# A change to a kernel

A Trainium2 kernel in Tile. Each change is traced through the code before it is run; then its result is given, and at the end why.

## The inputs

From the reference program:

~~~python
D_MODEL = 1024
BATCH = 1
SEQ = 256
DEPTH = 1
PLE_DIM = 256
RMS_EPS = 1e-6
A_HEAD_DIM = 64
A_HEADS = D_MODEL // 128
A_WIDTH = A_HEADS * A_HEAD_DIM
MOBA_BLOCK = 256
MOBA_TOPK = 3
Q_CHUNK = 16
REL_BUCKETS = 32
REL_MAX_EXACT = REL_BUCKETS // 2
REL_MAX_DIST = 128
B_HEAD_DIM = 64
B_HEADS = D_MODEL // 128
B_WIDTH = B_HEADS * B_HEAD_DIM
DECAY_RANK = 64
ICLR_RANK = 64
GN_EPS = 64e-5
A_COLS = 4 * A_WIDTH
RW_COLS = 4 * B_WIDTH + DECAY_RANK + ICLR_RANK
IN_COLS = A_COLS + RW_COLS + 2 * D_MODEL
DEPTH_2 = 2
MLA_HEADS = 4
QK_NOPE = 128
QK_ROPE = 64
V_HEAD = 128
Q_RANK = 384
KV_RANK = 256
ROPE_THETA = 10000.0
Q_BLOCK = 128
HG_HEADS = 4
HG_KEY = 128
HG_VAL = 128
HG_CHUNK = 64
MLA_WIDTH = MLA_HEADS * V_HEAD
HG_WIDTH = HG_HEADS * HG_VAL
HG_FDIM = HG_HEADS * HG_KEY
MIX_WIDTH = MLA_WIDTH + HG_WIDTH
IN_COLS_2 = Q_RANK + KV_RANK + QK_ROPE + 2 * HG_FDIM + 2 * HG_WIDTH
DENSE_FF = 2816
N_EXPERTS = 8
TOP_K = 2
EXPERT_FF = 3584
N_DENSE = (DEPTH_2 + 1) // 2
def setup_inputs(seed=0):
    out = dict(first_inputs(seed))
    for name, value in second_inputs(seed + 1).items():
        if name != "x":
            out[name + "_2"] = value
    return out
def setup_inputs(seed=0):
    import zlib
    import numpy as np
    out = dict(_drawn_inputs(seed))
    spreads = {}
    factors = {'ln_x_b': 2.746,
     'mix_norm_2': 3.002,
     'q_a_norm_2': 8.0,
     'kv_a_norm_2': 5.475,
     'hg_out_norm_2': 4.654,
     'ffn_norm_2': 8.0,
     'hg_lower_bounds_2': 3.458}
    for name, (base, spread) in spreads.items():
        noise = np.random.default_rng([zlib.crc32(name.encode()), seed]).standard_normal(out[name].shape)
        drawn = base * np.exp(spread * noise) if base else spread * noise
        out[name] = __import__('jax').numpy.asarray(drawn.astype(out[name].dtype))
    for name, factor in factors.items():
        out[name] = (out[name] * factor).astype(out[name].dtype)
    return out
~~~

## The kernel

This version passes the check below. Parts that the changes do not touch are left out, as marked.

~~~python
import functools
import math
from contextlib import ExitStack
import numpy as np
import concourse.bass as bass
import concourse.tile as tile
from concourse import mybir
from concourse._compat import with_exitstack
RANK = [0, 1, 5, 2, 6, 3, 7, 4]
FEW = 5
SLOTS = [128 if r < FEW else 64 for r in RANK]
def shape_constants():
# ... lines 13 to 15 left out
    ident = np.eye(128, dtype=f)
# ... lines 17 to 28 left out
    S, T = np.meshgrid(i, i, indexing="ij")
# ... lines 30 to 32 left out
    inv = (10000.0 ** (-np.arange(0, 64, 2) / 64.0)).astype(f)
# ... lines 34 to 51 left out
def layouts(inputs):
# ... lines 53 to 57 left out
    gu = np.stack([np.asarray(inputs[f"moe_w_{s}_2"])[0].reshape(8, 4, 2, 128, 7, 512) for s in ("gate", "up")], 1)
    out["moe_gu"] = np.ascontiguousarray(gu.transpose(0, 5, 2, 1, 4, 3, 6)).reshape(8, 7, 4, 2, 128, 1024)
    return out
def column_of(shapes, names):
    at, n = {}, 0
    for s in names:
        at[s] = n
# ... lines 65 to 73 left out
P, T = 128, 256
# ... lines 75 to 81 left out
EPS, EPSGN = 1e-6, 64e-5
class Builder:
    def __init__(self, ctx, tc, a):
        self.ctx, self.tc, self.nc, self.a = ctx, tc, tc.nc, a
        pool = lambda name, bufs, **k: ctx.enter_context(tc.tile_pool(name=name, bufs=bufs, **k))
        self.cp = pool("const", 1)
        self.wr = pool("weights", NR)
        self.ap = pool("acts", NA)
        self.sp = pool("small", 2)
        self.ps = pool("psum", 3, space=PSUM)
        self.dr = pool("scratch", 1, space=bass.MemoryType.DRAM)
        self.queue = []
        self.uid = 0
# ... lines 95 to 107 left out
    def half(self, s="h", n=64, dt=F32):
        t = self.ap.tile([P, 512], dt, tag="h", name=self.name(s), bufs=NH)
        return t.rearrange("p (i t) -> p i t", t=n)
    def small(self, n, s="s", bufs=None, dt=F32):
        return self.sp.tile([P, n], dt, tag=f"{s}{n}", name=self.name(s), bufs=bufs)
    def mm(self):
        return self.ps.tile([P, 512], F32, tag="mm", name=self.name("mm"))
    def sm(self):
        return self.ps.tile([P, 512], F32, tag="sm", name=self.name("sm"))
    def at(self):
        return self.ps.tile([P, 512], F32, tag="at", name=self.name("at"), bufs=2)
# ... lines 119 to 122 left out
    def after(self, line, gen, ahead=0):
# ... lines 124 to 126 left out
        return self.later(gen, ahead=ahead)
    def fill(self, n=1):
        for _ in range(n):
            for entry in list(self.queue):
                line, ahead = entry
# ... lines 132 to 147 left out
        for _ in gen:
            self.fill(per)
    def load_w(self, src, kc, n, spread=None, raw=None, ready=False):
# ... lines 151 to 165 left out
    def wsrc(self, w, r0, kc, c0, n):
        return w[r0:r0 + P * kc, c0:c0 + n].rearrange("(k p) n -> p k n", p=P)
    def pass3(self, out, wh, wl, xh, xl, first, last):
        mm = self.nc.tensor.matmul
        mm(out, wh, xh, start=first, stop=False)
        mm(out, wh, xl, start=False, stop=False)
        mm(out, wl, xh, start=False, stop=last)
    def span(self, x, kcs, w, c0, nts, bank, k0, kk, load=None, first=None, last=None):
        xh, xl = x
        gw = nts * P
        first = k0 == 0 if first is None else first
        last = k0 + kk == kcs if last is None else last
# ... lines 178 to 203 left out
    def dense_late(self, x, kcs, w, n, evac, wait=3, order=(0, 1)):
        half = kcs // 2
# ... lines 206 to 222 left out
    def dense_tok(self, x, kcs, w, c0, dst, rt):
        xh, xl = x
        mm = self.nc.tensor.matmul
        outs = [self.mm() for _ in range(2)]
        for k0 in range(0, kcs, 2):
            wh, wl = self.load_w(self.wsrc(w, k0 * P, 2, c0, 512), 2, 512)
# ... lines 229 to 239 left out
    def setup(self):
# ... lines 241 to 251 left out
        self.ident = cp.tile([P, P], F32, name="ident")
# ... lines 253 to 264 left out
        for i, (parts, _) in enumerate(groups):
# ... lines 266 to 269 left out
    def spread(self, inv, heads, width, bank=None):
# ... lines 271 to 283 left out
    def head_inv(self, sq, heads, width, scale, bias, newton=True, floor=None):
# ... lines 285 to 294 left out
        inv = self.small(16, "inv")[:, :2 * heads]
# ... lines 296 to 319 left out
    def split(self, parts, gain=None, s="x"):
        nc = self.nc
        hs, ls = [], []
        k0 = 0
# ... lines 324 to 354 left out
    ps = B.at()
    for _ in range(n):
        B.nc.tensor.matmul(ps[:, :r.shape[-1]], l, r, start=True, stop=True)
def warm(B, x, func):
    w = B.small(2, "warm")
    B.nc.scalar.activation(w[0:1, 0:1], x, AF.Square)
    B.nc.scalar.activation(w[0:1, 1:2], w[0:1, 0:1], func)
class Norm:
    def __init__(self, B, nfeat, s="rstd"):
        self.B, self.nfeat, self.s, self.acc = B, nfeat, s, [None] * len(nfeat)
    def add(self, x, i=0):
        B, nc = self.B, self.B.nc
# ... lines 367 to 375 left out
        B, nc, m, s = self.B, self.B.nc, len(self.nfeat), self.s
# ... lines 377 to 388 left out
class Normed:
    def __init__(self, B, X, gain):
        self.B, self.X, self.gain = B, X, gain
        self.h, self.l = [], []
        self.norm = Norm(B, [1024])
        self.x = (lambda k: self.h[k // 4][:, k % 4, :]), (lambda k: self.l[k // 4][:, k % 4, :])
    def pair(self, k0):
        return self.X[k0 // 4][:, k0 % 4:k0 % 4 + 2, :]
    def split(self, k0):
        B, nc = self.B, self.B.nc
# ... lines 399 to 416 left out
        B.nc.scalar.activation(t, y, AF.Tanh, scale=0.5)
        B.nc.vector.scalar_tensor_tensor(y, t, 1.0, y, op0=ALU.add, op1=ALU.mult)
AT1 = 300
KAPPA = math.exp(-0.5)
def residual_in(B):
    X = [B.act4("X"), B.act4("X")]
    def loads():
# ... lines 424 to 432 left out
    B.blk64, B.anti, B.llmask = t[:, 0:128], t[:, 128:256], t[:, 256:384]
    B.eye64 = t[:, 384:448]
    B.tm = [t[:, 448 + 64 * i:512 + 64 * i] for i in range(6)]
    B.tmt = [t2[:, i, :] for i in range(6)]
    B.ups = B.half("ups", 512)[:, 0, :]
# ... lines 438 to 446 left out
    ps = B.at()
# ... lines 448 to 451 left out
    B.strips = d
    yield
def attention(B, q, k, va, y):
    nc = B.nc
    for h in range(8):
        if h % 2 == 0:
            hank = B.half("hank", 256)
            d = B.strips
            src = bass.AP(tensor=d.tensor, offset=d.offset + h * 384, ap=[[1, 128], [384, 2], [1, 256]])
            nc.sync.dma_start(hank, src)
        hs = slice(64 * (h % 2), 64 * (h % 2) + 64)
        yield from softmax_pv(B, [(q[hs, h // 2, :], k[hs, h // 2, :])], (B.anti, hank[:, h % 2, :]),
                              [va[:, j, h * 64:(h + 1) * 64] for j in range(2)], hs, y[hs, h // 2, :], None)
def softmax_pv(B, qk, bias, vs, rows, out, causal, scale=1.0, bank=None):
    nc = B.nc
    bank = bank or B.at
    ps = bank()
# ... lines 469 to 494 left out
    pt = bank()
# ... lines 496 to 507 left out
def rwkv(B, R, K, V, wd, Y):
    nc, v = B.nc, B.v1
    mm = nc.tensor.matmul
# ... lines 511 to 530 left out
    inv = B.head_inv(sq, 8, 64, 1.0, None, floor=1e-24)
    yield
    for b, ps in enumerate(B.spread(inv, 8, 64)):
# ... lines 534 to 541 left out
    nc.scalar.activation(e1, cs, AF.Exp, scale=-KAPPA)
    nc.vector.tensor_sub(sig, cs, sig)
    e3 = sig
    nc.scalar.activation(e3, sig, AF.Exp, scale=-KAPPA)
    e2 = cs
    nc.scalar.activation(e2, cs, AF.Exp, scale=KAPPA)
# ... lines 548 to 574 left out
        ps = B.sm().rearrange("p (a t) -> p a t", t=T)
# ... lines 576 to 586 left out
        ps = B.sm().rearrange("p (a t) -> p a t", t=T)
# ... lines 588 to 591 left out
    inv = B.head_inv(sqt, 8, 64, 1.0 / 64, EPSGN)
    yield
    for b, ps in enumerate(B.spread(inv, 8, 64)):
# ... lines 595 to 600 left out
def rwkv_core(B, ar, bk, V, e1, Y):
    nc = B.nc
    mm = nc.tensor.matmul
# ... lines 604 to 612 left out
        ps = i8(B.sm())
# ... lines 614 to 616 left out
        ps = i8(B.sm())
# ... lines 618 to 642 left out
        ps = i8(B.sm())
# ... lines 644 to 669 left out
    X, W, G, N0, RW = (B.half(s) for s in ("X", "W", "G", "N0", "RW"))
# ... lines 671 to 673 left out
    ps = each(lambda o, i, h: mm(o, Tt[rows(h), i, :], X[rows(h), i, :], start=True, stop=True))
# ... lines 675 to 682 left out
    ps = each(lambda o, i, h: mm(o, W[rows(h), i, :], LM(i, h)[rows(h), 0:64], start=True, stop=True))
# ... lines 684 to 686 left out
    S = {1: iv(N0, 0)}
    for c in range(1, 3):
        ps = B.sm()[:, :P].rearrange("p (h t) -> p h t", t=64)
# ... lines 690 to 704 left out
def block1(B, start):
    nc, a, v = B.nc, B.a, B.v1
    w_in = a["w_in"][0]
    X, loads = residual_in(B)
# ... lines 709 to 727 left out
    wd = B.small(T, "wd", bufs=1)
# ... lines 729 to 745 left out
    B.later(rwkv(B, cr, ck, cv, wd, yb), ahead=AHEAD)
# ... lines 747 to 770 left out
        nc.scalar.activation(g, g, AF.Tanh, scale=0.5)
# ... lines 772 to 775 left out
        nc.vector.scalar_tensor_tensor(o, o, 1.0, ps, op0=ALU.add, op1=ALU.mult)
    def second(nt, n, ps):
        o = gb[nt // 4][:, nt % 4:nt % 4 + n, :]
        nc.vector.scalar_tensor_tensor(o, o, 1.0, ps, op0=ALU.add, op1=ALU.mult)
# ... lines 780 to 790 left out
    copy = lambda dst, s=1.0: (lambda nt, n, ps: nc.scalar.activation(dst[nt // 4][:, nt % 4:nt % 4 + n, :], ps, AF.Copy,
                                                                      scale=s))
    B.later(start)
    B.run(B.dense(ms, 8, a["w_out"][0], 0, 1024, copy(y, 0.25)))
    _, r = B.rstds([(y, 1024)], "rstd")[0]
    X, loads = residual_in(B)
    for _ in loads:
# ... lines 798 to 803 left out
    for kc in range(8):
# ... lines 805 to 808 left out
    hs = B.split(X, s="h")
    nxt = Normed(B, X, lambda k: B.v2("mix_norm_2", k))
    def ple(nt, n, ps):
        t = B.half("t", T)[:, :n, :]
        nc.scalar.activation(t, ps, AF.Tanh, scale=0.5)
# ... lines 814 to 823 left out
def start2(B):
# ... lines 825 to 827 left out
    B.swap, B.causal, rc = t[:, 0:128], t[:, 128:256], t[:, 896:898]
    B.hmask = [t[:, 256 + 128 * i:384 + 128 * i] for i in range(5)]
    lb = cp.tile([P, 8], F32, name="lb")
    B.lb, B.omlb = lb[:, 0:4], lb[:, 4:8]
    l0 = B.half("lbs", 512)[:, 0, 0:16]
    x0, x1 = B.v2("hg_lower_bounds_2", 0, 4), B.v2("hg_lower_bounds_2", 4, 4)
# ... lines 834 to 848 left out
    nc.sync.dma_start(pi_, bass.AP(tensor=pos.tensor, offset=pos.offset, ap=[[0, P], [1, T]]))
# ... lines 850 to 872 left out
    warm(B, B.cos[0:1, 0:1], AF.Sqrt)
def rope(B, x):
    nc = B.nc
    n = x.shape[1]
    ps = B.at()[:, :n * T].rearrange("p (n t) -> p n t", t=T)
    tmp = B.half("ropet", T)[:, :n, :]
    nc.tensor.matmul(ps, B.swap, x, start=True, stop=True)
# ... lines 880 to 882 left out
def hgrn_scores(B, l, q, z, A0, A1):
    nc = B.nc
    mm, V = nc.tensor.matmul, nc.vector
    k, g = B.tmp4("k"), B.tmp4("g")
    nc.scalar.activation(k, z, AF.Sigmoid, scale=-1.0)
# ... lines 888 to 891 left out
    if l:
        for h in range(4):
            V.tensor_scalar(z[:, h], z[:, h], B.omlb[:, h:h + 1], B.lb[:, h:h + 1], op0=ALU.mult, op1=ALU.add)
            nc.scalar.activation(k[:, h], k[:, h], AF.Copy, scale=B.omlb[:, h:h + 1])
# ... lines 896 to 899 left out
    for j in range(2):
        ps = B.sm().rearrange("p (h t) -> p h t", h=4)
        for h in range(4):
            mm(ps[:, h, :], tile(k, j)[:, h], tile(q, j)[:, h], start=True, stop=True)
        V.tensor_mul(dst[j], ps, B.ident[:, None, :].to_broadcast([P, 4, P]))
# ... lines 905 to 910 left out
    for lv in range(8):
        m = 1 << lv
        if lv == 7:
            ps = B.sm().rearrange("p (h t) -> p h t", h=4)
            for h in range(4):
                mm(ps[:, h, :], ke[:, h, 0:P], qe[:, h, P:], start=True, stop=True)
            nc.scalar.copy(A0[:, :, P:], ps)
            yield
            break
        ps = B.sm().rearrange("p (j h t) -> p j h t", j=2, h=4)
# ... lines 921 to 934 left out
        nxt = B.half("et", 512)[:, 0, :512 // m]
        V.tensor_mul(nxt, two[:, :, 0], two[:, :, 1])
        et = nxt
        yield
        for j in range(2):
# ... lines 940 to 944 left out
            else:
                for n in range(0, P, 2 * m):
                    nc.scalar.copy(dst[j][n:n + m, :, n + m:n + 2 * m], ps[n:n + m, j, :, :m])
        yield
def hgrn_out(B, l, A0, A1, iv, out):
    nc = B.nc
    mm = nc.tensor.matmul
    sq = B.tmp4("osq")
    for pair in range(2):
        s = slice(2 * pair, 2 * pair + 2)
        ps = B.sm().rearrange("p (h t) -> p h t", h=2)
# ... lines 956 to 962 left out
    inv = B.head_inv(sq, 4, 128, 1.0 / 128, EPS)
    yield
    for pair, ps in enumerate(B.spread(inv, 4, 128)):
        s = slice(2 * pair, 2 * pair + 2)
        nc.vector.tensor_mul(out[:, s], out[:, s], ps)
    yield
def mixer(B, l, X, N, done, ahead=lambda: None):
    nc, a, v = B.nc, B.a, B.v2
    mm = nc.tensor.matmul
# ... lines 972 to 978 left out
    A0, A1 = B.act("A0").rearrange("p (h t) -> p h t", h=4), B.half("A1", 128)
# ... lines 980 to 983 left out
    line = B.later(hgrn_scores(B, l, hq, hf, A0, A1), ahead=HAHEAD)
    cq, ckv = B.act4("cq"), B.act4("ckv")
    B.run(B.dense(xs, 8, w, 0, 384, plain(cq)), PER)
    def load_kv(k0, kk):
        def spread(r3, hi_, lo_):
            m = kk * 384
            h3, l3 = (t[:, :m].rearrange("p (k n) -> p k n", k=kk) for t in (hi_, lo_))
            for d, n, s in ((0, 320, 0), (320, 64, 256)):
                nc.scalar.copy(h3[:, :, d:d + n], r3[:, :, s:s + n])
                nc.vector.tensor_sub(l3[:, :, d:d + n], r3[:, :, s:s + n], h3[:, :, d:d + n].bitcast(F32))
            return h3, l3
        return B.load_w(B.wsrc(w, k0 * P, kk, 384, 320), kk, 320, spread)
    B.run(B.dense(xs, 8, w, 384, 384, plain(ckv), step=384, load=load_kv), PER)
    kpe = ckv[:, 2, :]
    cqs = B.split([cq[:, 0:3]], lambda k: v("q_a_norm_2", l * 3 + k), "cq")
    cks = B.split([ckv[:, 0:2]], lambda k: v("kv_a_norm_2", l * 2 + k), "ck")
    (_, rq), (rkt, rk) = B.rstds([([cq[:, 0:3]], 384), ([ckv[:, 0:2]], 256)], "rq")
    rope(B, ckv[:, 2:3, :])
    qn, qpe = B.act4("qn"), B.half("qpe", T)
    def load_q(k0, kk):
        def spread(r3, hi_, lo_):
            r4 = r3[:, 0, :].rearrange("p (h n) -> p h n", n=192)
            for s0, s1, d0 in ((0, 128, 0), (128, 192, 512)):
                h3, l3 = (t[:, d0:d0 + 4 * (s1 - s0)].rearrange("p (h n) -> p h n", h=4) for t in (hi_, lo_))
                nc.scalar.copy(h3, r4[:, :, s0:s1])
                nc.vector.tensor_sub(l3, r4[:, :, s0:s1], h3.bitcast(F32))
            return hi_[:, None, :768], lo_[:, None, :768]
        return B.load_w(B.wsrc(a["w_q_b_2"][l], k0 * P, 1, 0, 768), 1, 768, spread)
# ... lines 1012 to 1021 left out
    wkv = [B.load_w(B.wsrc(a["w_kv_b_2"][l], k * P, 1, 0, 1024), 1, 1024) for k in range(2)]
    xh, xl = cks
    banks = B.banks(4)
    for k in range(2):
        hv, lv = (x[:, 0, :] for x in wkv[k])
        for h in range(4):
            c = slice(h * 256, h * 256 + 128)
            B.pass3(banks[h // 2][:, h % 2, :], hv[:, c], lv[:, c], xh(k), xl(k), k == 0 and h % 2 == 0, k == 1 and h % 2 == 1)
# ... lines 1030 to 1032 left out
    outs = [B.mm() for _ in range(2)]
    for k in range(2):
        hv, lv = (x[:, 0, :].rearrange("p (h n) -> p h n", n=256)[:, :, 128:256] for x in wkv[k])
        for tt in range(2):
            ts = slice(tt * P, tt * P + P)
            mm(outs[tt], xh(k)[:, ts], hv, start=k == 0, stop=False)
            mm(outs[tt], xh(k)[:, ts], lv, start=False, stop=False)
            mm(outs[tt], xl(k)[:, ts], hv, start=False, stop=k == 1)
    for i in range(2):
        nc.scalar.activation(vt[:, i, :], outs[i], AF.Copy, scale=rkt[:, i:i + 1])
    B.fill(PER)
    B.run(B.dense(cqs, 3, None, 0, 768, qout, step=768, load=load_q), PER)
    ao = B.act4("ao")
    def head(h):
        hs = slice(64 * (h % 2), 64 * (h % 2) + 64)
        return softmax_pv(B, [(qn[:, h, :], kn[:, h, :]), (qpe[hs, h // 2, :], kpe[hs, :])], None,
                          [vt[:, j, h * P:(h + 1) * P] for j in range(2)], slice(0, P), ao[:, h, :], B.causal,
                          192 ** -0.5, (B.at, B.sm)[h // 2])
    def heads():
        yield from together(*(head(h) for h in range(4)))
        if l:
            warm(B, ao[0:1, 3, 0:1], AF.Sqrt)
    B.later(heads(), ahead=AHEAD)
    oh, ol = B.act4("oh", F32R), B.act4("ol", F32R)
    def gate(nt, n, ps):
        while line:
            B.fill()
        s = slice(nt, nt + n)
# ... lines 1061 to 1063 left out
        nc.scalar.copy(oh[:, s], ro[:, s])
        nc.vector.tensor_sub(ol[:, s], ro[:, s], oh[:, s].bitcast(F32))
    B.run(B.dense(xs, 8, w, 2240, 512, gate), PER)
    ahead()
    B.drain()
    rh, rl = (lambda k: oh[:, k, :]), (lambda k: ol[:, k, :])
    ah, al = B.split([ao], s="o")
    ahead()
    os_ = (lambda k: ah(k) if k < 4 else rh(k - 4)), (lambda k: al(k) if k < 4 else rl(k - 4))
    B.run(B.dense_late(os_, 8, a["w_out_2"][l], 1024, residual(B, X, done), order=(1, 0)))
def residual(B, X, done=None):
    def f(nt, n, ps):
        x = X[nt // 4][:, nt % 4:nt % 4 + n, :]
        B.nc.vector.tensor_add(x, ps, x)
        if done:
            done(nt)
    return f
def ffn(B, X, N, done):
    nc, a, v = B.nc, B.a, B.v2
    xs = N.x
    N.finish()
    r = N.r
    FF = 2816
    hh = [B.act4("hh", F32R) for _ in range(6)]
    hl = [B.act4("hl", F32R) for _ in range(6)]
    for g0 in range(0, FF, 256):
        G = B.half("G", T)
        def gate(nt, n, ps, G=G):
            nc.vector.tensor_mul(G, ps, B.bc(r, n))
            nc.scalar.activation(G, G, AF.Silu)
        def up(nt, n, ps, G=G, g=g0 // 256):
            t = B.half("t", T)
            nc.vector.tensor_mul(t, ps, B.bc(r, n))
            nc.vector.tensor_mul(t, t, G)
            s = slice(2 * (g % 2), 2 * (g % 2) + 2)
            nc.scalar.copy(hh[g // 2][:, s, :], t)
            nc.vector.tensor_sub(hl[g // 2][:, s, :], t, hh[g // 2][:, s, :].bitcast(F32))
        B.run(B.dense(xs, 8, a["dense_w_gate_2"][0], g0, 256, gate))
        B.run(B.dense(xs, 8, a["dense_w_up_2"][0], g0, 256, up))
    warm(B, hh[5][0:1, 1, 0:1].bitcast(F32), AF.Sqrt)
    hid = (lambda k: hh[k // 4][:, k % 4, :]), (lambda k: hl[k // 4][:, k % 4, :])
    B.run(B.dense(hid, 22, a["dense_w_down_2"][0], 0, 1024, residual(B, X, done)))
# ... lines 1106 to 1147 stand in the diff
            self.tiles[e, key] = functools.partial(self.B.load_w, src, kc, w, raw=raw, ready=True)
    def split(self, n=1):
        for _ in range(n):
            key = self.keys.pop(0)
            parts = self.tiles[key]()
            self.tiles[key] = lambda parts=parts: parts
    def get(self, key):
        while key not in self.tiles:
            self.fetch()
        while key in self.keys:
            self.split()
        return self.tiles.pop(key)()
class Router:
    def __init__(self, B, X):
        nc, a = B.nc, B.a
        self.B, self.X = B, X
        c3, c3r = B.half("c3", 512)[:, 0, :416], B.half("c3r", 256, F32R)[:, 0, :]
        nc.sync.dma_start(c3, a["c3"])
        self.iota, self.iota2 = c3[:, 128:256], c3[:, 256:384]
        self.tie, self.eid, self.ranks, self.slots = (c3[:, 384 + 8 * i:392 + 8 * i] for i in range(4))
        self.before, self.each = (c3r[:, s:s + P] for s in (0, 128))
        nc.vector.tensor_copy(self.before, c3[:, 0:128])
        nc.vector.tensor_copy(self.each, B.ones)
        rw = B.small(64, "rw", bufs=1)
        nc.sync.dma_start(rw.rearrange("p (k e) -> p k e", e=E), a["moe_router_2"][0].rearrange("(k p) e -> p k e", p=P))
        r3 = rw.rearrange("p (k e) -> p k e", e=E)
        nc.vector.tensor_mul(r3, r3, B.v2("ffn_norm_2", 8, 8)[:, :, None].to_broadcast([P, 8, E]))
        self.rw = rw
        self.xt = self.ht = self.acc = None
        self.ss = B.small(8, "ss", bufs=1).rearrange("p (t k) -> p t k", t=2)
    def chunk(self, k0):
        B, nc = self.B, self.B.nc
        mm = nc.tensor.matmul
        if k0 == 0:
            self.ht = [[B.act("ht", F32R) for _ in range(2)] for _ in range(2)]
            self.acc = B.at()
        x = self.X[k0 // 4][:, k0 % 4:k0 % 4 + 2, :]
        for i in range(2):
            k = k0 + i
            for tt in range(2):
                ts = slice(tt * P, tt * P + P)
                mm(self.acc[:, tt * E:(tt + 1) * E], x[:, i, ts], self.rw[:, k * E:(k + 1) * E],
                   start=k == 0 and tt == 0, stop=k == 7 and tt == 1)
        pt = B.sm().rearrange("p (t i n) -> p t i n", t=2, i=2)
        for tt in range(2):
            for i in range(2):
                nc.tensor.transpose(pt[:, tt, i, :], x[:, i, tt * P:tt * P + P], B.ident)
        for tt in range(2):
            x = pt[:, tt].rearrange("p i n -> p (i n)")
            h, l = (y[:, k0 * P:(k0 + 2) * P] for y in self.ht[tt])
            nc.scalar.copy(h, x)
            nc.vector.tensor_sub(l, x, h.bitcast(F32))
        for tt in range(2):
            x = pt[:, tt].rearrange("p i n -> p (i n)")
            sq = B.half("sq", 512)[:, 0, :T]
            nc.scalar.activation(sq, x, AF.Square, accum_out=self.ss[:, tt, k0 // 2:k0 // 2 + 1])
    def finish(self):
        B, nc = self.B, self.B.nc
        mm, V = nc.tensor.matmul, nc.vector
        h = self.ht[1][0]
        busy(B, h[:, 896:1024], h[:, 512:1024], BUSY)
        W = B.small(192, "route", bufs=1)
        self.gates, self.gates0 = (B.small(32, s, bufs=1).rearrange("p (t e g) -> p t e g", t=2, g=2)
                                   for s in ("gates", "gates0"))
        t3 = lambda i: W[:, 16 * i:16 * i + 16].rearrange("p (t e) -> p t e", e=E)
        L, idx, key, oh1, oh2, L2, g1, pos, p1 = (t3(i) for i in range(9))
# ... lines 1214 to 1216 left out
        b8 = lambda x: x[:, :, None].to_broadcast([P, 2, E])
        V.tensor_copy(idx, self.iota[:, None, 0:E].to_broadcast([P, 2, E]))
        V.tensor_scalar(idx, idx, -100.0, None, op0=ALU.add)
        V.tensor_copy(L, self.acc[:, 0:16].rearrange("p (t e) -> p t e", e=E))
        def first(l, m, oh):
            V.tensor_reduce(m, l, axis=AX.X, op=ALU.max)
            V.tensor_tensor(key, l, b8(m), op=ALU.is_equal)
            V.tensor_mul(key, idx, key)
            V.tensor_reduce(i1, key, axis=AX.X, op=ALU.min)
# ... lines 1226 to 1230 left out
        mask = mr.rearrange("p (t e) -> p t e", e=E)
        V.tensor_add(mask, oh1, oh2)
        pr = B.sm()
        p3 = pr[:, :16].rearrange("p (t e) -> p t e", e=E)
        mm(pr[:, :16], self.before, mr, start=True, stop=False)
        mm(p3[:, 1], self.each, mr[:, 0:E], start=False, stop=False)
        mm(pr[:, 16:24], self.each, mr[:, 0:E], start=False, stop=False)
        mm(pr[:, 16:24], self.each, mr[:, E:2 * E], start=False, stop=True)
# ... lines 1239 to 1243 left out
        big = O[:, 64:128].rearrange("p (q e) -> p q e", e=E)
        self.sel = sel = O[:, 128:192].rearrange("p (q e) -> p q e", e=E)
        prod = B.half("prod", 512)[:, 0, :128].rearrange("p (t q e) -> p t q e", t=2, e=E)
        rows = lambda x: x[:, None, :].to_broadcast([P, E, E])
        cols = lambda x: x[:, :, None].to_broadcast([P, E, E])
# ... lines 1249 to 1256 left out
        self.pos0, self.pos = pos, O[:, 192:208].rearrange("p (t e) -> p t e", e=E)
# ... lines 1258 to 1260 left out
        who = B.small(8, "who", bufs=1, dt=I32)
        V.tensor_copy(who, idf)
        self.who = who
        def gating():
            rt = B.small(2, "rstdt")
            V.tensor_reduce(rt, self.ss, axis=AX.X, op=ALU.add)
            nc.scalar.activation(rt, rt, AF.Sqrt, bias=B.eps6, scale=1.0 / 1024)
            V.reciprocal(rt, rt)
            V.tensor_copy(self.gates[:, :, :, 1], rt[:, :, None].to_broadcast([P, 2, E]))
            V.tensor_copy(self.gates0[:, :, :, 1], rt[:, :, None].to_broadcast([P, 2, E]))
# ... lines 1271 to 1282 left out
            V.tensor_tensor(big, cols(self.slots), sel, op=ALU.mult)
# ... lines 1284 to 1289 left out
    def residual(self):
        B = self.B
        self.xt = [B.act("xt") for _ in range(2)]
        for x, (h, l) in zip(self.xt, self.ht):
            B.nc.vector.tensor_add(x, h.bitcast(F32), l.bitcast(F32))
def dispatch(B, R, pair, pos, gates, slots, out):
    nc = B.nc
    mm = nc.tensor.matmul
    D = B.half("D", 512, F32R)[:, 0, :].rearrange("p (t s) -> p t s", t=2)
    for tt in range(2):
        for j in range(2):
            nc.vector.tensor_scalar(D[:, tt, j * P:(j + 1) * P], R.iota if slots[2 * pair + j] == P else R.iota2,
                                    pos[:, tt, 2 * pair + j:2 * pair + j + 1], None, op0=ALU.is_equal)
    if R.gating:
        R.gating()
        R.gating = None
    place = lambda: (B.tmp, B.raw)[pair % 2]("xh", F32R)
    xh = [[place().rearrange("p (k s) -> p k s", s=T) for _ in range(2)] for _ in range(2)]
    out["xh"] = xh
    for k2 in range(4):
        ps = (B.at if pair == 0 and k2 > 1 else B.sm)().rearrange("p (k s) -> p k s", s=T)
        for i in range(2):
            k = k2 * 2 + i
            for tt in range(2):
                for half in range(2):
                    mm(ps[:, i, :], R.ht[tt][half][:, k * P:(k + 1) * P], D[:, tt, :], start=tt + i + half == 0,
                       stop=tt + i + half == 3)
        for i in range(2):
            k = k2 * 2 + i
            g = B.v2("ffn_norm_2", 8 + k)
            h, l = (xh[half][k // 4][:, k % 4, :] for half in range(2))
            nc.scalar.activation(h, ps[:, i, :], AF.Copy, scale=g)
            few = [slots[2 * pair + j] < P for j in range(2)]
            if not any(few):
                nc.vector.scalar_tensor_tensor(l, ps[:, i, :], g, h.bitcast(F32), op0=ALU.mult, op1=ALU.subtract)
                continue
            for j in range(2):
                s = slice(j * P + 64 * few[j], (j + 1) * P)
                to = h if few[j] else l
                nc.vector.scalar_tensor_tensor(to[:, s], ps[:, i, s], g, h[:, s].bitcast(F32), op0=ALU.mult,
                                               op1=ALU.subtract)
        yield
    pg = B.sm()
    for j in range(2):
        for tt in range(2):
            mm(pg[:, 2 * j:2 * j + 2], D[:, tt, j * P:(j + 1) * P].bitcast(F32), gates[:, tt, 2 * pair + j, :],
               start=tt == 0 and j == 0, stop=tt == 1 and j == 1)
    sg = B.small(4, "sg", bufs=3)
    nc.vector.tensor_copy(sg, pg[:, 0:4])
    out["sg"] = sg
    yield
    pt = B.sm()
    for j in range(2):
        for tt in range(2):
            nc.tensor.transpose(pt[:, j * T + tt * P:j * T + (tt + 1) * P], D[:, tt, j * P:(j + 1) * P].bitcast(F32), B.ident)
    DT = B.half("DT", 512, F32R)[:, 0, :].rearrange("p (e t) -> p e t", e=2)
# ... lines 1346 to 1463 stand in the diff
    DT, sg = S["DT"], S["sg"][:, 2 * j:2 * j + 1]
    yh, yl = B.tmp("yh", F32R), B.tmp("yl", F32R)
    for n in range(2):
        s = slice(n * 512, n * 512 + 512)
        nc.scalar.activation(yh[:, s], dn[n], AF.Copy, scale=sg)
        nc.vector.scalar_tensor_tensor(yl[:, s], dn[n], sg, yh[:, s].bitcast(F32), op0=ALU.mult, op1=ALU.subtract)
    yield
    for n in range(2):
        for tt in range(2):
            s = slice(n * 512, n * 512 + 512)
            ps = B.sm()
            mm(ps, DT[:, j, tt * P:(tt + 1) * P], yh[:, s], start=True, stop=False)
            mm(ps, DT[:, j, tt * P:(tt + 1) * P], yl[:, s], start=False, stop=True)
            nc.vector.tensor_add(R.xt[tt][:, s], R.xt[tt][:, s], ps)
            if last is not None:
                last.part(tt, n)
    yield
class Finish:
    def __init__(self, B, xt, gain):
        self.B, self.xt, self.gain = B, xt, gain
        self.o = [B.act("o") for _ in range(2)]
        self.ss = B.small(4, "fss", bufs=1)
    def part(self, tt, n):
        B, nc = self.B, self.B.nc
        s = slice(n * 512, n * 512 + 512)
        ss, o = self.ss[:, 2 * tt:2 * tt + 2], self.o[tt]
        sq = B.half("fsq", 512)[:, 0, :]
        nc.scalar.activation(sq, self.xt[tt][:, s], AF.Square, accum_out=ss[:, n:n + 1])
        if n == 0:
            return
        nc.vector.tensor_mul(o[:, :512], self.xt[tt][:, :512], self.gain[:, :512])
        nc.vector.tensor_add(ss[:, 0:1], ss[:, 0:1], ss[:, 1:2])
        nc.scalar.activation(ss[:, 0:1], ss[:, 0:1], AF.Sqrt, bias=B.eps6, scale=1.0 / 1024)
        nc.vector.reciprocal(ss[:, 0:1], ss[:, 0:1])
        nc.scalar.activation(o[:, :512], o[:, :512], AF.Copy, scale=ss[:, 0:1])
# ... lines 1499 to 1530 stand in the diff
    R.finish()
    def gain():
        g, f = B.raw("gfin"), a["final_norm_2"]
        nc.sync.dma_start(g, bass.AP(tensor=f.tensor, offset=f.offset, ap=[[0, P], [1, 1024]]))
        return g
    for q in range(1, E):
        ahead.who[q] = nc.values_load(R.who[0:1, q:q + 1], engines=(mybir.EngineType.SP,), min_val=0, max_val=E - 1,
                                      skip_runtime_bounds_check_because="the sum of a one-hot row times 0 .. 7")
    experts(B, R, R.pos, R.gates, SLOTS, gain, ahead)
    most = nc.values_load(R.most[0:1, 0:1], min_val=0, max_val=256)
    with B.tc.If(most > 0):
        pos2 = B.small(16, "pos2", bufs=1).rearrange("p (t e) -> p t e", e=E)
        nc.vector.tensor_sub(pos2, R.pos0, R.cap[:, None, :].to_broadcast([P, 2, E]))
        experts(B, R, pos2, R.gates0, [P] * E, gain, Ahead(B, [B.act] * 10))
def program(B):
    B.setup()
    X, n0 = block1(B, start2(B))
    nf = Normed(B, X, lambda k: B.v2("ffn_norm_2", k))
    mixer(B, 0, X, n0, done=nf.chunk)
    n1 = Normed(B, X, lambda k: B.v2("mix_norm_2", 8 + k))
    ffn(B, X, nf, n1.chunk)
    pre = Ahead(B, slots=SLOTS)
    steps = iter((lambda: pre.fetch(PRE[0], B.act), lambda: (pre.fetch(PRE[1], B.act), pre.fetch(PRE[2], B.tmp))))
    R = Router(B, X)
    mixer(B, 1, X, n1, R.chunk, lambda: next(steps)())
    pre.fetch(PRE[3], B.raw)
    pre.split(PRE[4])
    pre.fetch(PRE[4])
    pre.fetch(PRE[5], B.act)
    moe(B, R, pre)
@with_exitstack
def kernel_body(ctx: ExitStack, tc: tile.TileContext, a):
    B = Builder(ctx, tc, a)
    program(B)
_OUTS = [((1, 256, 1024), "float32")]
def kernel(**inputs):
# ... lines 1567 to 1569 left out
    from concourse import mybir as _mybir
    from concourse.bass_utils import run_bass_kernel_spmd as _run
# ... lines 1572 to 1584 left out
~~~

## The check

Each version is built for the chip and then run in the instruction-level simulator with its race detector on. The run must end, and the outputs must be finite and agree with the reference within bounds. A version can fail by a data race, a semaphore race, a deadlock, NaN or inf, wrong values, a read of memory that it has not written, or a refusal by the build. The simulator fills memory that was never written with NaN and refuses most reads of bytes that still belong to an earlier tile. Tile gives a tile its slot at its first write; tiles of one tag take their slots in the order in which the code first writes them, while other ready work may be reordered; a deadlock over slots is found when the kernel is built. The race detector takes semaphore waits and drains, with what follows from them, as order. Queue order serves between TensorE's matmuls and transposes, except in the row-tile case below; on another engine it does not order a compute instruction's write after an earlier compute instruction's read, whatever the distance. It also counts as data races, when nothing orders them, two engines on one PSUM bank and 32-partition quadrant, reads included; two matmuls from different row tiles of one tiling mode into one bank and quadrant; and two Pool instructions in which different Q7 cores both read or both write the same 16 partitions, the cores being counted from each operand's start partition. A wait on an engine's compute instruction covers its earlier compute instructions. Most reads of SBUF or PSUM bytes last written under another tensor's name are refused, padding included.

## Change 1, to the kernel above

~~~diff
--- before.py
+++ after.py
@@ -1106,42 +1106,44 @@
 E, FF, CAP = 8, 3584, 128
 BUSY = 8
 PRE = 10, 8, 2, 4, 4, 6
-WHOLE = 1, 3, 5
-def expert_loads(B, e, who=None):
+BLOCKS = 7
+WHOLE = 0, 2
+DOWNS = (), (), (0,), (1, 2, 3)
+def expert_loads(B, who):
     a = B.a
-    if who is None:
-        gu, wd = a["moe_gu"][e], a["moe_w_down_2"][0, e]
-    else:
-        gu, wd = a["moe_gu"][bass.ds(who, 1)][0], a["moe_w_down_2"][0][bass.ds(who, 1)][0]
-    for g in range(8):
-        if g < 7:
-            for k0 in range(0, 8, 2):
-                for i, key in enumerate("gu"):
-                    yield (key, g, k0), gu[g, k0 // 2, i].rearrange("p (k n) -> p k n", k=2), 2, 512
-        if g == 7 and e == E - 1:
-            for n in range(2):
-                for k in (0, 2):
-                    yield ("d", 6, n, k), B.wsrc(wd, 6 * 512 + k * P, 2, n * 512, 512), 2, 512
-        elif g:
-            for k in range(4):
-                yield ("d", g - 1, k), B.wsrc(wd, (g - 1) * 512 + k * P, 1, 0, 1024), 1, 1024
+    gate_up, down = a["moe_gu"], a["moe_w_down_2"][0]
+    of = lambda w, e: w[e] if who[e] is None else w[bass.ds(who[e], 1)][0]
+    def downs(i, k):
+        e, g = divmod(i, BLOCKS)
+        yield i + 1, e, ("d", g, k), B.wsrc(of(down, e), g * 512 + k * P, 1, 0, 1024), 1, 1024
+    last = E * BLOCKS - 1
+    for i in range(last + 1):
+        e, g = divmod(i, BLOCKS)
+        for k in range(4):
+            for j, key in enumerate("gu"):
+                yield i, e, (key, g, 2 * k), of(gate_up, e)[g, k, j].rearrange("p (k n) -> p k n", k=2), 2, 512
+            for kd in DOWNS[k] if i else ():
+                yield from downs(i - 1, kd)
+    for n in range(2):
+        for k in (0, 2):
+            yield last + 1, e, ("d", g, n, k), B.wsrc(of(down, e), g * 512 + k * P, 2, n * 512, 512), 2, 512
 class Ahead:
     def __init__(self, B, ring=(), slots=None):
         self.B, self.slots = B, slots
         self.who = [None] * E
-        self.loads = ((e, load) for e in range(E) for load in expert_loads(B, e, self.who[e]))
+        self.loads = expert_loads(B, self.who)
         self.keys, self.tiles, self.ring = [], {}, list(ring)
     def fetch(self, n=1, place=None):
         for _ in range(n):
-            e, (key, src, kc, w) = next(self.loads)
+            i, e, key, src, kc, w = next(self.loads)
             at = place or self.ring.pop(0)
-            while e and not place and at != self.B.act:
+            while i >= BLOCKS and not place and at != self.B.act:
                 at = self.ring.pop(0)
             self.ring.append(at)
             raw = at("ring")[:, :WT]
             view = raw.rearrange("p (k n) -> p k n", k=kc)
             self.B.nc.sync.dma_start(view, src)
-            if self.slots and self.slots[e] < P and key[0] == "d" and key[1] in WHOLE:
+            if self.slots and self.slots[e] < P and key[0] == "d" and key[2] in WHOLE:
                 self.tiles[e, key] = lambda view=view: view
                 continue
             self.keys.append((e, key))
@@ -1346,118 +1348,105 @@
     nc.vector.tensor_copy(DT, pt.rearrange("p (e t) -> p e t", e=2))
     out["DT"] = DT
     yield
-def expert_few(B, e, S, dn, ahead):
-    nc = B.nc
-    mm = nc.tensor.matmul
-    j = e % 2
-    X = lambda k: S["xh"][0][k // 4][:, k % 4, j * P:(j + 1) * P]
-    inv = S["sg"][:, 2 * j + 1:2 * j + 2]
-    get = lambda key: ahead.get((e, key))
-    def down(g, hid):
-        for k in range(4):
-            w = get(("d", g, k))
-            if g in WHOLE:
-                for n in range(2):
-                    mm(dn[n][0:64, :], hid[:, k, :], w[:, 0, n * 512:n * 512 + 512], start=False, stop=False)
-                continue
-            wh, wl = w
-            f, l = g == 0 and k == 0, g == 6 and k == 3
-            for n in range(2):
-                c = slice(n * 512, n * 512 + 512)
-                mm(dn[n], hid[:, k, :], wh[:, 0, c], start=f, stop=False)
-                mm(dn[n], hid[:, k, :], wl[:, 0, c], start=False, stop=l)
-    prev = None
-    for g in range(7):
-        G, U = B.mm(), B.mm()
-        for k0 in range(0, 8, 2):
-            gh, gl = get(("g", g, k0))
-            uh, ul = get(("u", g, k0))
-            for k in range(2):
-                f, l = k0 + k == 0, k0 + k == 7
-                x = X(k0 + k)
-                mm(G, x, gh[:, k, :], start=f, stop=False)
-                mm(G, x, gl[:, k, :], start=False, stop=l)
-                mm(U, x, uh[:, k, :], start=f, stop=False)
-                mm(U, x, ul[:, k, :], start=False, stop=l)
-        gs, us = B.half("hs", 512)[:, 0, :], B.half("hu", 512)[:, 0, :]
-        nc.scalar.activation(gs, G, AF.Copy, scale=inv)
-        nc.scalar.activation(us, U, AF.Copy, scale=inv)
-        if prev is not None:
-            down(g - 1, prev)
+class Block:
+    def __init__(self, B, e, g, S, ahead):
+        self.B, self.e, self.g = B, e, g
+        self.j = e % 2
+        self.xh, self.inv = S["xh"], S["sg"][:, 2 * self.j + 1:2 * self.j + 2]
+        self.get = lambda *key: ahead.get((e, key))
+        self.G, self.U = B.mm(), B.mm()
+    def x(self, half, k):
+        return self.xh[half][k // 4][:, k % 4, self.j * P:(self.j + 1) * P]
+    def gate_up(self, k0):
+        mm = self.B.nc.tensor.matmul
+        G, U = self.G, self.U
+        gh, gl = self.get("g", self.g, k0)
+        uh, ul = self.get("u", self.g, k0)
+        for k in range(2):
+            f, l = k0 + k == 0, k0 + k == 7
+            x0, x1 = self.x(0, k0 + k), self.x(1, k0 + k)
+            mm(G, x0, gh[:, k, :], start=f, stop=False)
+            mm(G, x0, gl[:, k, :], start=False, stop=False)
+            mm(U, x0, uh[:, k, :], start=f, stop=False)
+            mm(U, x0, ul[:, k, :], start=False, stop=False)
+            mm(G, x1, gh[:, k, :], start=False, stop=l)
+            mm(U, x1, uh[:, k, :], start=False, stop=l)
+    def evict(self):
+        nc, s = self.B.nc, self.B.half("hs", 512)[:, 0, :]
+        nc.scalar.activation(s, self.G, AF.Silu, scale=self.inv)
+        nc.vector.scalar_tensor_tensor(s, self.U, self.inv, s, op0=ALU.mult, op1=ALU.mult)
+        self.s = s
+    def features(self):
+        B, nc = self.B, self.B.nc
+        pt = B.sm()
+        for i in range(4):
+            nc.tensor.transpose(pt[:, i * P:(i + 1) * P], self.s[:, i * P:(i + 1) * P], B.ident)
+        self.hh, self.hl = B.half("hh", P, F32R), B.half("hl", P, F32R)
+        p4 = pt.rearrange("p (k s) -> p k s", s=P)
+        nc.scalar.copy(self.hh, p4)
+        nc.vector.tensor_sub(self.hl, p4, self.hh.bitcast(F32))
+    def down(self, dn, k):
+        mm = self.B.nc.tensor.matmul
+        wh, wl = self.get("d", self.g, k)
+        f, l = self.g == 0 and k == 0, self.g == BLOCKS - 1 and k == 3
+        for n in range(2):
+            c = slice(n * 512, n * 512 + 512)
+            mm(dn[n], self.hh[:, k, :], wh[:, 0, c], start=f, stop=False)
+            mm(dn[n], self.hh[:, k, :], wl[:, 0, c], start=False, stop=False)
+            mm(dn[n], self.hl[:, k, :], wh[:, 0, c], start=False, stop=l)
+    def down_last(self, dn):
+        mm = self.B.nc.tensor.matmul
+        for n in range(2):
+            for k0 in (0, 2):
+                wh, wl = self.get("d", self.g, n, k0)
+                for i in range(2):
+                    mm(dn[n], self.hh[:, k0 + i, :], wh[:, i, :], start=False, stop=False)
+                    mm(dn[n], self.hl[:, k0 + i, :], wh[:, i, :], start=False, stop=False)
+                    mm(dn[n], self.hh[:, k0 + i, :], wl[:, i, :], start=False, stop=k0 + i == 3)
+class BlockFew(Block):
+    def gate_up(self, k0):
+        mm = self.B.nc.tensor.matmul
+        G, U = self.G, self.U
+        gh, gl = self.get("g", self.g, k0)
+        uh, ul = self.get("u", self.g, k0)
+        for k in range(2):
+            f, l = k0 + k == 0, k0 + k == 7
+            x = self.x(0, k0 + k)
+            mm(G, x, gh[:, k, :], start=f, stop=False)
+            mm(G, x, gl[:, k, :], start=False, stop=l)
+            mm(U, x, uh[:, k, :], start=f, stop=False)
+            mm(U, x, ul[:, k, :], start=False, stop=l)
+    def evict(self):
+        nc = self.B.nc
+        self.s = [self.B.half(s, 512)[:, 0, :] for s in ("hs", "hu")]
+        for s, ps in zip(self.s, (self.G, self.U)):
+            nc.scalar.activation(s, ps, AF.Copy, scale=self.inv)
+    def features(self):
+        B, nc = self.B, self.B.nc
         f = B.half("hf", 512)[:, 0, :].rearrange("p (a k s) -> p a k s", a=2, s=64)
-        for a, x in enumerate((gs, us)):
+        for a, x in enumerate(self.s):
             pt = B.sm()
             for i in range(4):
                 nc.tensor.transpose(pt[:, i * P:(i + 1) * P], x[:, i * P:(i + 1) * P], B.ident)
             nc.vector.tensor_reduce(f[:, a], pt.rearrange("p (k c s) -> p k s c", c=2, s=64), axis=AX.X, op=ALU.add)
         nc.scalar.activation(f[:, 0], f[:, 0], AF.Silu)
         nc.vector.tensor_mul(f[:, 0], f[:, 0], f[:, 1])
-        prev = f[:, 0]
-        if g not in WHOLE:
-            prev = B.half("hh", P, F32R)
-            nc.scalar.copy(prev[:, :, 0:64], f[:, 0])
-            nc.vector.tensor_sub(prev[:, :, 64:128], f[:, 0], prev[:, :, 0:64].bitcast(F32))
-        yield
-    down(6, prev)
-def expert(B, e, S, dn, ahead):
-    nc = B.nc
-    mm = nc.tensor.matmul
-    j = e % 2
-    xh = S["xh"]
-    X = lambda half, k: xh[half][k // 4][:, k % 4, j * P:(j + 1) * P]
-    inv = S["sg"][:, 2 * j + 1:2 * j + 2]
-    get = lambda key: ahead.get((e, key))
-    def down(g, hid):
-        hh, hl = hid
-        if g == 6 and e == E - 1:
-            for n in range(2):
-                for k0 in (0, 2):
-                    wh, wl = get(("d", g, n, k0))
-                    for i in range(2):
-                        mm(dn[n], hh[:, k0 + i, :], wh[:, i, :], start=False, stop=False)
-                        mm(dn[n], hl[:, k0 + i, :], wh[:, i, :], start=False, stop=False)
-                        mm(dn[n], hh[:, k0 + i, :], wl[:, i, :], start=False, stop=k0 + i == 3)
-            return
-        for k in range(4):
-            wh, wl = get(("d", g, k))
-            f, l = g == 0 and k == 0, g == 6 and k == 3
-            for n in range(2):
-                c = slice(n * 512, n * 512 + 512)
-                mm(dn[n], hh[:, k, :], wh[:, 0, c], start=f, stop=False)
-                mm(dn[n], hh[:, k, :], wl[:, 0, c], start=False, stop=False)
-                mm(dn[n], hl[:, k, :], wh[:, 0, c], start=False, stop=l)
-    prev = None
-    for g in range(7):
-        G, U = B.mm(), B.mm()
-        for k0 in range(0, 8, 2):
-            gh, gl = get(("g", g, k0))
-            uh, ul = get(("u", g, k0))
-            for k in range(2):
-                f, l = k0 + k == 0, k0 + k == 7
-                x0, x1 = X(0, k0 + k), X(1, k0 + k)
-                mm(G, x0, gh[:, k, :], start=f, stop=False)
-                mm(G, x0, gl[:, k, :], start=False, stop=False)
-                mm(U, x0, uh[:, k, :], start=f, stop=False)
-                mm(U, x0, ul[:, k, :], start=False, stop=False)
-                mm(G, x1, gh[:, k, :], start=False, stop=l)
-                mm(U, x1, uh[:, k, :], start=False, stop=l)
-        s = B.half("hs", 512)[:, 0, :]
-        nc.scalar.activation(s, G, AF.Silu, scale=inv)
-        nc.vector.scalar_tensor_tensor(s, U, inv, s, op0=ALU.mult, op1=ALU.mult)
-        if e == E - 1 and g == 6:
-            warm(B, s[0:1, 0:1], AF.Sqrt)
-        if prev is not None:
-            down(g - 1, prev)
-        pt = B.sm()
-        for i in range(4):
-            nc.tensor.transpose(pt[:, i * P:(i + 1) * P], s[:, i * P:(i + 1) * P], B.ident)
-        hh, hl = B.half("hh", 512, F32R)[:, 0, :], B.half("hl", 512, F32R)[:, 0, :]
-        nc.scalar.copy(hh, pt)
-        nc.vector.tensor_sub(hl, pt, hh.bitcast(F32))
-        v4 = lambda x: x.rearrange("p (k s) -> p k s", s=P)
-        prev = v4(hh), v4(hl)
-        yield
-    down(6, prev)
+        self.f = f[:, 0]
+        self.hh = B.half("hh", P, F32R)[:, :2, :]
+        odd = self.f[:, 1:4:2, :]
+        nc.scalar.copy(self.hh[:, :, 0:64], odd)
+        nc.vector.tensor_sub(self.hh[:, :, 64:128], odd, self.hh[:, :, 0:64].bitcast(F32))
+    def down(self, dn, k):
+        mm = self.B.nc.tensor.matmul
+        w = self.get("d", self.g, k)
+        f, l = self.g == 0 and k == 1, self.g == BLOCKS - 1 and k == 3
+        for n in range(2):
+            c = slice(n * 512, n * 512 + 512)
+            if k in WHOLE:
+                mm(dn[n][0:64, :], self.f[:, k, :], w[:, 0, c], start=False, stop=False)
+            else:
+                mm(dn[n], self.hh[:, k // 2, :], w[0][:, 0, c], start=f, stop=False)
+                mm(dn[n], self.hh[:, k // 2, :], w[1][:, 0, c], start=False, stop=l)
 def combine(B, R, j, S, dn, last=None):
     nc = B.nc
     mm = nc.tensor.matmul
@@ -1499,32 +1488,51 @@
         nc.vector.scalar_tensor_tensor(o[:, s], self.xt[tt][:, s], ss[:, 0:1], self.gain[:, s], op0=ALU.mult, op1=ALU.mult)
         (nc.scalar if tt else nc.sync).dma_start(B.a["out"][0, tt * P:(tt + 1) * P, :], o)
 def experts(B, R, pos, gates, slots, gain, ahead):
-    S = {}
+    S, nxt = {}, None
     coming = dispatch(B, R, 0, pos, gates, slots, S)
     for _ in range(5):
         next(coming)
-    left = None
-    for e in range(E):
-        nxt = {}
-        if e % 2 and e + 1 < E:
+    prev = left = None
+    def down(k):
+        if prev is not None:
+            prev.down(prev.dn, k)
+    for i in range(E * BLOCKS):
+        e, g = divmod(i, BLOCKS)
+        if g == 0 and e and e % 2 == 0:
+            S = nxt
+        if g == 0 and e % 2 and e + 1 < E:
+            nxt = {}
             coming = dispatch(B, R, e // 2 + 1, pos, gates, slots, nxt)
-        dn = [B.at() for _ in range(2)]
-        for g, _ in enumerate((expert if slots[e] == P else expert_few)(B, e, S, dn, ahead)):
-            if g == 0 and left is not None:
-                next(left, None)
-            if e == 0 and g == 4 and R.xt is None:
-                R.residual()
-            if g >= 1 and coming is not None:
-                next(coming, None)
-        left = combine(B, R, e % 2, S, dn, Finish(B, R.xt, gain()) if e == E - 1 else None)
-        next(left)
-        if coming is not None:
-            for _ in coming:
-                pass
-            coming = None
-            if e % 2:
-                S = nxt
-    for _ in left:
+        b = (Block if slots[e] == P else BlockFew)(B, e, g, S, ahead)
+        for k in range(4):
+            b.gate_up(2 * k)
+            if k == 0 and prev is not None:
+                prev.features()
+            if k == 1 and g == 1:
+                if left is not None:
+                    for _ in left:
+                        pass
+                dn = [B.at() for _ in range(2)]
+            if k == 3:
+                b.evict()
+            if prev is not None:
+                if k == 2 and prev.g == 0:
+                    prev.dn = dn
+                for kd in DOWNS[k]:
+                    prev.down(prev.dn, kd)
+        if e == 0 and g == 4 and R.xt is None:
+            R.residual()
+        if coming is not None and (e or g):
+            next(coming, None)
+        if prev is not None and prev.g == BLOCKS - 1:
+            left = combine(B, R, prev.j, prev.S, dn)
+            next(left)
+        b.S, b.dn = S, None if g == 0 else dn
+        prev = b
+    warm(B, prev.s[0:1, 0:1], AF.Sqrt)
+    prev.features()
+    prev.down_last(dn)
+    for _ in combine(B, R, prev.j, S, dn, Finish(B, R.xt, gain())):
         pass
 def moe(B, R, ahead):
     nc, a = B.nc, B.a
~~~

### Trace

1. Diff in order. Hunk 1: `BLOCKS = 7`, `WHOLE` goes from block numbers 1, 3, 5 to feature chunks 0, 2; `DOWNS` is added; `expert_loads` becomes one stream over 56 blocks that yields six fields; `Ahead.fetch` tests `i >= BLOCKS` and `key[2] in WHOLE` (tags of `B.act`, `B.tmp`, `B.raw`). Hunk 2: `expert_few` and `expert` become `BlockFew` and `Block` (PSUM tags `mm`, `sm`; half tiles `hs`, `hu`, `hf`, `hh`, `hl`; accumulators `dn` of tag `at`). Hunk 3: `experts` runs 56 blocks, does the down products of block i-1 inside block i, and moves `dn`, `combine`, `dispatch` and `warm`.

2. Do loads and gets follow the same order? At i = 0 the stream yields g/u for 0, 2, 4, 6: 8 loads. At i = 1 it yields g0 u0, g2 u2, g4 u4, d0, g6 u6, d1 d2 d3: 12 loads. The consumer at i = 1 does `gate_up(0)`, `gate_up(2)`, `gate_up(4)`, `prev.down(.., 0)`, `gate_up(6)`, then downs 1, 2, 3. The orders agree. At i = 55 the downs of block 54 are served, and the tail yields ("d", 6, n, k) with e = 7, g = 6 left from the loop; `down_last` gets (n, k0) in that order. The orders match to the end.

3. Does prefetch see the right expert? PRE sums to 10 + 8 + 2 + 4 + 4 + 6 = 34 loads. Block 0 has 8 and blocks 1 and 2 have 12 each, 32 in all, so the 34 end in block 3 of expert 0, with `who[0]` None. `ahead.who[q]` is set before `experts` draws more, and `of` reads `who[e]` when each load is yielded. The old rule dropped non-act places from e = 1; the new one drops them from index 7, whose first load is also expert 1's first gate load. Closed.

4. `key[2] in WHOLE` with `self.slots[e] < P`: RANK gives SLOTS = 128, 128, 64, 128, 64, 128, 64, 128, so experts 2, 4 and 6 keep chunks 0 and 2 as the raw FP32 view. `BlockFew.down` takes `w[:, 0, c]` for k in WHOLE and `w[0]`, `w[1]` otherwise, which agrees. The four-field tail keys belong to expert 7, with 128 slots, so they are split. In the second call slots is None and every block is `Block`. Closed.

5. Lifetimes in `experts`. At i = 0 there is no prev, and `b.dn` is None without reading `dn`. At i = 1, k = 1, two `at` tiles are made; at k = 2 `prev.dn = dn`. At i = 7 block 6 finishes on expert 0's `dn`, then `combine` and `next(left)` evacuate both banks. At i = 8, k = 1, the rest of `left` runs and new `dn` tiles are made in the two slots. `at` has 2 buffers, and the evacuation is in the code before the new first write. No slot cycle shows.

6. Is `nxt` full when used? For e = 1 the dispatch is created at i = 7; steps at i = 7 to 10 give the four xh parts, 11 gives `sg`, 12 `DT`, 13 the end. At i = 14 `S = nxt`. `prev.S` still names the old dictionary for expert 1's combine. For pair 0, five steps run first and the step at i = 1 gives `DT`, read from i = 7 on. Closed.

7. Operands. `self.hh` of the few form is a half tile cut to two chunks; the copies write columns 0:64 and 64:128 of both, and `down` reads `self.hh[:, k // 2, :]` for k = 1 and 3, that is 0 and 1. All bytes read are written. `warm(B, prev.s[0:1, 0:1], ...)` runs with expert 7, a `Block`, whose `s` is one AP. `G`, `U` start at k0 + k = 0 and stop at 7. These hold.

8. The accumulation groups on `dn`. `Block.down` has `f = self.g == 0 and k == 0`, and k = 0 is its first product: `DOWNS = (), (), (0,), (1, 2, 3)`. The last has stop at k = 3, or in `down_last`. Experts 0, 1, 3, 5, 7 are right.

9. `BlockFew.down` has `f, l = self.g == 0 and k == 1, ...`. Does k = 1 come first? Trace expert 2: block 14 is g = 0; its downs run at i = 15. `dn` is made at k = 1. At k = 2 `down(dn, 0)` runs: k is in WHOLE, so `mm(dn[n][0:64, :], self.f[:, k, :], w[:, 0, c], start=False, stop=False)` is the first write of each bank. At k = 3 `down(dn, 1)` runs `mm(dn[n], self.hh[:, 0, :], w[0][:, 0, c], start=True, stop=False)` over all 128 partitions and 512 columns of the same bank. Both are TensorE on one tile, so the printed order holds.

10. What does that start do? The Trainium skill's PSUM page says a matmul with `first_mm` clears the written bits of its bank and quadrants and overwrites the elements it writes. Partitions 0:64 hold chunk 0's product, and the product of chunk 1 replaces it. Nothing repeats chunk 0. So 128 of the 3584 features of experts 2, 4 and 6 vanish from the result, for all their slots, in both halves of 512 outputs. In the code before, the `start` product had g = 0, k = 0, ahead of every WHOLE product.

11. Does an earlier refusal come first? The same product with start=False lands on a bank whose bits the previous expert's full-width matmuls set, so it adds onto old contents before being overwritten. Whether the simulator counts that add as a read of another tile's bytes is not shown in the printed lines; the skill's PSUM page describes accumulate or overwrite without an error. What was there is finite and is discarded at k = 1, so no NaN remains.

12. Size: 1 of 28 chunks is lost, roughly a fifth of an affected expert's contribution in norm (sqrt of 1/28 is 0.19). A lost part of that size should exceed a reasonable bound. The loss is certain on every schedule, since experts 2, 4 and 6 always run `BlockFew`. No race or slot cycle was found in steps 2 to 7. The forecast is finite, wrong values; a refusal at the stale accumulate is the lesser possibility.

Verdict before the run: it gives wrong values (chance of passing: 4 in 100).

### Result

The version read memory that it had not written, or went out of bounds.

~~~text
RuntimeError: Attempt to read data for psum tensor at_2007_11993 (id: 372) accessed memory that's potentially conflicting with
  - at_1697_10819 (line 118, id: 340)
~~~

## Trying a fix

Step 11, on steps 9 and 10: `at_2007_11993` (id 372) is likely a `dn` bank of expert 2, read by chunk 0's `start=False` product before any start, and `at_1697_10819` (id 340) is its slot's earlier tile. A full-width product must come first, another last; whole chunks 1, 2 fit.

~~~diff
--- before.py
+++ after.py
@@ -1108,5 +1108,5 @@
 PRE = 10, 8, 2, 4, 4, 6
 BLOCKS = 7
-WHOLE = 0, 2
+WHOLE = 1, 2
 DOWNS = (), (), (0,), (1, 2, 3)
 def expert_loads(B, who):
@@ -1434,11 +1434,11 @@
         self.f = f[:, 0]
         self.hh = B.half("hh", P, F32R)[:, :2, :]
-        odd = self.f[:, 1:4:2, :]
-        nc.scalar.copy(self.hh[:, :, 0:64], odd)
-        nc.vector.tensor_sub(self.hh[:, :, 64:128], odd, self.hh[:, :, 0:64].bitcast(F32))
+        ends = self.f[:, 0:4:3, :]
+        nc.scalar.copy(self.hh[:, :, 0:64], ends)
+        nc.vector.tensor_sub(self.hh[:, :, 64:128], ends, self.hh[:, :, 0:64].bitcast(F32))
     def down(self, dn, k):
         mm = self.B.nc.tensor.matmul
         w = self.get("d", self.g, k)
-        f, l = self.g == 0 and k == 1, self.g == BLOCKS - 1 and k == 3
+        f, l = self.g == 0 and k == 0, self.g == BLOCKS - 1 and k == 3
         for n in range(2):
             c = slice(n * 512, n * 512 + 512)
~~~

Chunk 0 now opens each bank over all 128 partitions, the 64-partition products of chunks 1 and 2 add to it, and chunk 3 closes the group. The slice `0:4:3` gives chunks 0 and 3, which `k // 2` maps to 0 and 1. Load order and tile counts stay the same; raw views move from chunk 0 to chunk 1. The main risk is a later fault in the new schedule that the early refusal hid. Chance of passing: 87 in 100.

The patched version passed the check.

The pass confirms that opening the bank with a full-width start removes the refusal; the patched version was not run on a chip. It cures the fault, adds no order and keeps the block stream and two whole chunks per block, now 1 and 2. The three edits ran together, so none is proven alone. The try's demand for a full-width product last is not shown to be needed: no printed rule asks it, and the refusal turned on the first product alone. That the refused bank is expert 2's stays likely, not shown.

## Why change 1 failed

The rule is the check's own: "Most reads of SBUF or PSUM bytes last written under another tensor's name are refused, padding included", and an accumulating matmul onto set written bits reads its destination. Before the change, `WHOLE = 1, 3, 5` named blocks, so block 0 was never whole and its k = 0 product started the bank full width.

A chip would give wrong values instead: by the Trainium skill's PSUM page, the later `first_mm` matmul overwrites the elements it writes, so chunk 0's product in block 0 of those experts is lost without an error.

The trace in hindsight. Steps 9 and 10 reached the cause; step 12 ranked the outcomes wrongly, because step 11 had left the refusal open. Step 11 wrote that whether the add counts as a read of another tile's bytes "is not shown in the printed lines". The check's own text refuses most reads of such bytes, and step 11 itself had the matmul add onto old contents, which takes a read of them. The refusal comes at that matmul, before any output can be compared. Step 11 leaned instead on the skill's PSUM page, which describes the chip; that says nothing about the checker.

Step 10's count holds: the fault needs `self.g == 0`, so one chunk of 128 features of the 3584 is lost per affected expert. Step 12's estimate of the loss in norm was an assumption and never decided the result.

To carry over. When a change reorders or reroutes the matmuls of an accumulation group, check that in each bank and 32-partition quadrant of the new PSUM tile the first one issued carries `start=True`. It need not cover all the columns, since the start clears the written bits of the whole bank in the quadrants it writes. An accumulate into a reused slot whose written bits are set, before the new tile has been written there, is itself a read of the earlier tile, so the simulator refuses it before wrong values can show.
